# A change to a kernel

A Trainium2 kernel in raw Bass. Each change is traced through the code before it is run; then its result is given, and at the end why.

## The inputs

From the reference program:

~~~python
D_MODEL = 1024
BATCH = 1
SEQ = 256
DEPTH = 1
N_HEADS = 8
QK_NOPE_DIM = 64
QK_ROPE_DIM = 32
V_HEAD_DIM = 64
Q_LORA_RANK = 256
KV_LORA_RANK = 256
ROPE_THETA = 10000.0
ATTN_WIDTH = N_HEADS * V_HEAD_DIM
Q_BLOCK = 128
FOURIER_GROUPS = 8
FOURIER_GROUP_DIM = 64
FOURIER_WIDTH = FOURIER_GROUPS * FOURIER_GROUP_DIM
N_BRANCHES = 2
N_EXPERT_GROUPS = 4
EXPERTS_PER_GROUP = 8
N_EXPERTS = N_EXPERT_GROUPS * EXPERTS_PER_GROUP
TOP_K_INNER = 2
D_EXPERT = 256
N_ADA = 6
EPS = 1e-6
IN_SIZES = (Q_LORA_RANK, KV_LORA_RANK, QK_ROPE_DIM, FOURIER_WIDTH, N_BRANCHES * D_MODEL)
IN_SPLITS = tuple(int(v) for v in np.cumsum(IN_SIZES)[:-1])
IN_COLS = int(sum(IN_SIZES))
DEPTH_2 = 2
GRID_W = 64
CTX_LEN = 256
HEAD_DIM = 64
NA_HEADS = D_MODEL // 2 // HEAD_DIM
NA_WIN_ROWS = 8
NA_WIN_COLS = 16
DIFF_HEAD_DIM = 64
DIFF_V_DIM = 2 * DIFF_HEAD_DIM
DIFF_HEADS = D_MODEL // 2 // DIFF_V_DIM
NA_WIDTH = NA_HEADS * HEAD_DIM
DIFF_QK_WIDTH = DIFF_HEADS * 2 * DIFF_HEAD_DIM
N_MOD = 9
def setup_inputs(seed=0):
    out = dict(first_inputs(seed))
    for name, value in second_inputs(seed + 1).items():
        if name != "x":
            out[name + "_2"] = value
    return out
def setup_inputs(seed=0):
    import zlib
    import numpy as np
    out = dict(_drawn_inputs(seed))
    spreads = {}
    factors = {'g_norm_mix': 8.0,
     'g_q_lat': 8.0,
     'g_kv_lat': 8.0,
     'b_gates': 8.0,
     'g_norm_ffn': 2.821,
     'b_router_group': 6.133,
     'b_router_expert': 8.0,
     'na_rpb_2': 6.134}
    for name, (base, spread) in spreads.items():
        noise = np.random.default_rng([zlib.crc32(name.encode()), seed]).standard_normal(out[name].shape)
        drawn = base * np.exp(spread * noise) if base else spread * noise
        out[name] = __import__('jax').numpy.asarray(drawn.astype(out[name].dtype))
    for name, factor in factors.items():
        out[name] = (out[name] * factor).astype(out[name].dtype)
    return out
~~~

## The kernel

This version passes the check below. Parts that the changes do not touch are left out, as marked.

~~~python
import concourse.bass as bass
from concourse import mybir
from contextlib import ExitStack
import numpy as np
P = 128
D = 1024
KD = D // P
S = 256
TB = S // P
EPS = 1e-6
H1, NOPE, ROPE, VD = 8, 64, 32, 64
QKD = NOPE + ROPE
LORA = 256
KL = LORA // P
NG, NE8 = 4, 8
NEXP = NG * NE8
FU = 256
D_FF = 2816
FF_UNITS = D_FF // FU
NA_H, DF_H, HD = 8, 4, 64
NKT = 2 * TB
GRID = 64
LAM_INIT = 0.2
NEG = -1e30
PAGE = 2048
SLOTS = 3
UNIT_PAGES = 3
MSLOTS = 2
ADA, FIN, MOD0, MOD1 = 0, 48, 64, 136
NMOD = 208
_o = 0
VCOL = {}
# ... lines 33 to 36 left out
NVEC = _o
# ... lines 38 to 45 left out
NPAGES = _n
MOD_AT, _n = {}, 0
for _name, _c in (("first", 8), ("gates", 13), ("moe", NEXP), ("ctx_ff", FF_UNITS), ("ff00", FF_UNITS),
                  ("mixer", 1), ("ff01", FF_UNITS), ("ff10", FF_UNITS), ("cin", 6)):
    MOD_AT[_name] = _n
    _n += _c
NMODP = _n
assert 2 * NMODP == NMOD
MOE_ADA = (FIN + 16) // 2 - MOD_AT["moe"]
MOE_CTX = MOE_ADA + 10
assert 2 * (MOD_AT["moe"] + MOE_CTX - 1) >= MOD0 + 16
def build(nc, pages, mpages, acts, vecs, mbias, small):
    f32, f32r, bf16, i32 = mybir.dt.float32, mybir.dt.float32r, mybir.dt.bfloat16, mybir.dt.int32
    ALU, ACT, AX = mybir.AluOpType, mybir.ActivationFunctionType, mybir.AxisListType
    ctx = ExitStack()
    with ctx:
        def sb(name, shape, dt=f32):
            return ctx.enter_context(nc.sbuf_tensor(name, shape, dt))
        sems = {}
        def sem(name):
            if name not in sems:
                sems[name] = ctx.enter_context(nc.semaphore(name))
            return sems[name]
        raw = sb("raw", [P, SLOTS, PAGE])
        WH = sb("WH", [P, SLOTS, PAGE], f32r)
        WL = sb("WL", [P, SLOTS, PAGE], f32r)
        mraw = sb("mraw", [P, MSLOTS, PAGE])
        MACC = sb("MACC", [P, 2, 2, FU])
        HT = sb("HT", [P, KD, S])
        CT = sb("CT", [P, KD, S])
        YH = sb("YH", [P, KD, S], f32r)
        YL = sb("YL", [P, KD, S], f32r)
        YCH = sb("YCH", [P, KD, S], f32r)
        YCL = sb("YCL", [P, KD, S], f32r)
        XR = sb("XR", [P, KD, S])
        RT = sb("RT", [P, 2 * S])
        NA_ = sb("NA_", [P, KD])
        HG = sb("HG", [P, KD])
        MODT = sb("MODT", [P, NMOD, 2])
        MB = sb("MB", [P, NMOD, 2])
        V = sb("V", [P, NVEC])
        CA = sb("CA", [P, KD, 3])
        EPSC = sb("EPSC", [P, 1])
        ONES = sb("ONES", [P, P])
        ZW = sb("ZW", [P, P], bf16)
        SIL = sb("SIL", [P, 2, S])
        HH = sb("HH", [P, 2, S], f32r)
        HL = sb("HL", [P, 2, S], f32r)
        IDENT = sb("IDENT", [P, P])
        ROTB = sb("ROTB", [P, P])
        WRT = sb("WRT", [P, KD, NG + NEXP])
        BRT = sb("BRT", [P, NG + NEXP])
        REV = sb("REV", [P, NE8])
        INVF = sb("INVF", [QKD, 1])
        CTf = CT[:].rearrange("p k t -> p (k t)")
        DFTS = CTf[:, 0:1024].rearrange("p (t c n) -> p t c n", t=TB, c=2)
        DFTD = CTf[:, 1024:1280].rearrange("p (c n) -> p c n", c=2)
        WKR = CTf[:, 1280:1536].rearrange("p (k n) -> p k n", k=KD)
        ROTA = CTf[0:QKD, 1536:1536 + QKD]
        BTN = 5
        BT0 = CTf[:, 0:BTN * 6 * GRID].rearrange("p (h r c) -> p h r c", h=BTN, r=6)
        MASK = sb("MASK", [P, GRID])
        LAMT = sb("LAMT", [P, 8])
        ST = sb("ST", [P, 32])
        R = sb("R", [P, 11008])
        def reg(off, *dims, parts=P):
            n = int(np.prod(dims))
            v = R[0:parts, off:off + n]
            names = "abcd"[:len(dims)]
            if len(dims) == 1:
                return v
            return v.rearrange(f"p ({' '.join(names)}) -> p {' '.join(names)}",
                               **{names[i]: dims[i] for i in range(1, len(dims))})
        G = reg(0, 16, S)
        QK = reg(4096, 9, S, parts=QKD)
        POSI = reg(4096, S, parts=QKD).bitcast(i32)
        ANG = reg(4352, 2, S, parts=QKD)
        AK = reg(4864, 2, S, parts=QKD)
        U2 = reg(4096, TB, 2, 512)
        KH = reg(6400, H1, S, parts=QKD)
        QL = reg(6400, 4, S)
        V1 = reg(8448, TB, H1 * VD)
        FT = reg(9472, 4, S)
        LAMV = reg(9472, 4, HD)
        CSA = reg(10496, 2, S, parts=QKD)
        P1 = XR[:, 0:4, :].rearrange("p (a b) t -> p a b t", a=2)
        PT1 = XR[:, 4:8, :].rearrange("p (a b) t -> p a b t", a=2)
        RW = reg(4096, 8, 80)
        COMBT = reg(4096 + 640, S, parts=NEXP)
        CMASK = reg(4096 + 896, S, parts=NEXP)
        QA = reg(0, 4, S)
        KA = reg(1024, 4, 2 * S)
        VA = reg(3072, NKT, 512)
# ... lines 139 to 141 left out
        CSB = reg(10368, 2, S)
        MG = XR[:, 4:8, :]
        CG = reg(0, KD, S)
        UU = reg(2048, KD, S + 2)
        VV = reg(4112, KD, S)
        BV = reg(6160, KD, S)
        def bias_of(h):
            return BT0[:, h, :, :] if h < BTN else BT1[:, h - BTN, :, :]
        PS = [ctx.enter_context(nc.psum_tensor(f"bank{b}", [P, 512], f32)) for b in range(8)]
        ACC, GU, MODB, MISC = (0, 1, 2, 3), (4, 5), 6, 7
        slot = [sem(f"page_in_{i}") for i in range(SLOTS)]
        mslot = [sem(f"mod_page_in_{i}") for i in range(MSLOTS)]
        s_hi = sem("page_hi")
        s_lo = sem("page_lo")
        s_page = sem("page_used")
        s_macc = sem("mod_summed")
        s_modp = sem("mod_product")
        s_tile = sem("tile_done")
        s_fa = sem("act_read_tile")
        s_fd = sem("dve_read_tile")
        s_modev = sem("mod_taken")
        s_hid = sem("hid_done")
        s_hx = sem("hid_step")
        s_mx = sem("mod_step")
        s_silu = sem("silu_done")
        s_sq = sem("norm_squares")
        s_rt, s_ri, s_xr, s_yf, s_y = (sem("norm_root"), sem("norm_coef"), sem("norm_scaled"), sem("norm_result"),
                                         sem("norm_split"))
        s_ac, s_dc = sem("act_chain"), sem("dve_chain")
# ... lines 171 to 191 left out
        PA = PAGE_AT
        def sums(name, page):
            tile(name, 4, ACC, "dve", page=lambda i: page if i == 3 else None)
# ... lines 195 to 238 left out
        NA_N = NA_H * TB
# ... lines 240 to 253 left out
        DF_N = DF_H * TB
# ... lines 255 to 278 left out
        prev_free, last = {}, {}
# ... lines 280 to 283 left out
        def bank(name, i=0):
            return PS[tiles[name, i][0]]
        def opened(pe, name, i=0):
            if prev_free[name, i] is not None:
                pe.wait_ge(*prev_free[name, i])
            return bank(name, i)
        def filled(eng, name, i=0):
            eng.wait_ge(*tiles[name, i][1])
            return bank(name, i)
        OPERANDS = {"y": (YH, YL), "yc": (YCH, YCL)}
        NORMS = [
# ... lines 295 to 307 left out
        NCH = 4
        SPLITS = [sum(1 for x in NORMS[:n] if x[1] in OPERANDS) for n in range(len(NORMS) + 1)]
        N_SMALL, N_MID = 12, 4
        PASSES, _u = {}, 0
        for name, n, src, routed, acc, parts in (
                ("moe", NEXP, "y", True, "acc_moe", ((MOE_ADA, (0,)), (MOE_CTX - MOE_ADA, (1, 2)), (NEXP - MOE_CTX, (1, 2)))),
                ("ctx_ff", FF_UNITS, "yc", False, "acc_ctx", ((2, (1,)), (FF_UNITS - 2, (1,)))),
                ("ff00", FF_UNITS, "y", False, "acc_00", ((2, (1,)), (FF_UNITS - 2, (1,)))),
                ("ff01", FF_UNITS, "y", False, "acc_01", ((FF_UNITS, (1,)),)),
                ("ff10", FF_UNITS, "y", False, "acc_10", ((FF_UNITS, (1,)),)),
# ... lines 318 to 337 left out
        def _(sp):
            def page(p, i=0):
                if p >= SLOTS:
                    sp.wait_ge(s_lo, i * 2 * UNIT_PAGES + (p + 1 - SLOTS))
                sp.dma_start(raw[:, p % SLOTS, :], pages[i * 2 * UNIT_PAGES + p]).then_inc(slot[p % SLOTS], 16)
            def mod_page(m, i=0):
                if m >= MSLOTS:
                    sp.wait_ge(s_macc, i * 2 + (m + 1 - MSLOTS))
                sp.dma_start(mraw[:, m % MSLOTS, :], mpages[i * 2 + m]).then_inc(mslot[m % MSLOTS], 16)
            for m in range(MOD_AT["gates"]):
                mod_page(m)
# ... lines 349 to 372 left out
                    def unit(u, i, vectors, name=name):
                        for q in range(UNIT_PAGES):
                            page(PA[name] + UNIT_PAGES * u + q, i)
                        if vectors:
                            mod_page(MOD_AT[name] + u, i)
                    units(sp, PASSES[name][6], unit)
        @block.gpsimd
        def _(pool):
            def rest(p, i=0):
                pool.wait_ge(s_hi, i * SLOTS + (p + 1))
                nc.gpsimd.tensor_tensor(WL[:, p % SLOTS, :], raw[:, p % SLOTS, :], WH[:, p % SLOTS, :].bitcast(f32),
                                        ALU.subtract).then_inc(s_lo, 1)
            with pool.Fori(0, NPAGES // SLOTS) as i:
                for q in range(SLOTS):
                    rest(q, i)
            for p in range(NPAGES // SLOTS * SLOTS, NPAGES):
                rest(p)
        @block.tensor
        def _(pe):
            mm = nc.tensor.matmul
            def mm3(out, w, x, start, stop):
                mm(out, w[0], x[0], start=start, stop=False, skip_group_check=True)
                mm(out, w[0], x[1], start=False, stop=False, skip_group_check=True)
                return mm(out, w[1], x[0], start=False, stop=stop, skip_group_check=True)
            def mm3x(out, x, w, start, stop):
                mm(out, x[0], w[0], start=start, stop=False, skip_group_check=True)
                mm(out, x[1], w[0], start=False, stop=False, skip_group_check=True)
                return mm(out, x[0], w[1], start=False, stop=stop, skip_group_check=True)
            def arrived(p, i=0):
                pe.wait_ge(s_lo, i * 2 * UNIT_PAGES + (p + 1))
                return WH[:, p % SLOTS, :], WL[:, p % SLOTS, :]
            def shaped(pair, pattern, **sizes):
                return [x.rearrange(pattern, **sizes) for x in pair]
            def mod_product(m, i=0, nv=1):
                pe.wait_ge(s_macc, i * 2 + (m + 1))
                if m:
                    pe.wait_ge(s_modev, i * 2 + m)
                for b in range(2):
                    for vi in range(nv):
                        last = mm(PS[MODB][:, 2 * b + vi:2 * b + vi + 1], MACC[:, m % 2, vi, b * P:(b + 1) * P],
                                  ONES[:, 0:1], start=True, stop=True, skip_group_check=True)
                last.then_inc(s_modp, 1)
            def norm(n):
                ps = opened(pe, f"ss{n}")
                for k in range(KD):
                    if k % 2 == 0:
                        pe.wait_ge(s_sq, NCH * n + k // 2 + 1)
                    last = mm(ps[:, 0:S], ONES[:], XR[:, k, :], start=(k == 0), stop=(k == KD - 1))
                last.then_inc(s_tile, 1)
            def y_ready(n, k=KD - 1):
                pe.wait_ge(s_y, NCH * SPLITS[n] + k // 2 + 1)
            def linear(p, ps, x, ready=None, k_tiles=KD, wcol=FU, off=0, inc=True):
                w = shaped([a[:, 0:k_tiles * wcol] for a in arrived(p)], "p (k n) -> p k n", k=k_tiles)
                for b in range(2):
                    c = off + b * P
                    for k in range(k_tiles):
                        if ready is not None and b == 0 and k % 2 == 0:
                            ready(k)
                        last = mm3(ps[:, b * S:(b + 1) * S], [a[:, k, c:c + P] for a in w], [a[:, k, :] for a in x],
                                   k == 0, k == k_tiles - 1)
                if inc:
                    last.then_inc(s_page, 1)
                return last
            Y, YC = (YH, YL), (YCH, YCL)
# ... lines 437 to 465 left out
                    def down(b, j):
                        return mm3(PS[ACC[b // 2]][:, (b % 2) * S:(b % 2 + 1) * S],
                                   [a[:, j, b * P:(b + 1) * P] for a in w], (HH[:, j, :], HL[:, j, :]), False, True)
# ... lines 469 to 483 left out
            def before(name):
                last_read.clear()
                for b in range(8):
                    last_read[b] = None
                for key in order:
                    if key[0] == name:
                        break
                    if key[0] != "ss2":
                        last_read[tiles[key][0]] = tiles[key][2]
            pe.wait_ge(sem("ones"), 1)
            for m in range(MOD_AT["gates"]):
                mod_product(m)
            norm(0)
            linear(PA["win_q"], opened(pe, "q"), Y, ready=lambda k: y_ready(0, k))
            linear(PA["win_kv"], opened(pe, "kv"), Y)
            pe.wait_ge(sem("in_small"), 16 * N_SMALL)
            pe.wait_ge(s_yf, NCH)
            ps = opened(pe, "kr")
            for k in range(KD):
                last = mm(ps[NOPE:QKD, 0:S], WKR[:, k, :], XR[:, k, :], start=(k == 0), stop=(k == KD - 1))
            last.then_inc(s_tile, 1)
            for q in range(2):
# ... lines 506 to 508 left out
            for t in range(2):
                for k in range(KL):
                    last = mm(ps[:, t * S:(t + 1) * S], ONES[:], XR[:, t * KL + k, :], start=(k == 0), stop=(k == KL - 1))
            last.then_inc(s_tile, 1)
            m = MOD_AT["gates"]
# ... lines 514 to 551 left out
            for t in range(5):
                n = 512 if t < 4 else S
                ps = opened(pe, "rot", t)
                mm(ps[0:QKD, 0:n], ROTA[:], QKf[:, t * 512:t * 512 + n], start=True, stop=True).then_inc(s_tile, 1)
            mod_product(m)
            def scores1(h):
                ps = opened(pe, f"s{h}")
                if h == 0:
                    pe.wait_ge(sem("rope1"), 1)
                for qb in range(TB):
                    last = mm(ps[:, qb * S:(qb + 1) * S], QK[:, h, qb * P:(qb + 1) * P], KH[:, h, :],
                              start=True, stop=True)
                last.then_inc(s_tile, 1)
            def turn1(h):
                ps = opened(pe, f"pt{h}")
                pe.wait_ge(sem("pn1"), h + 1)
                for kb in range(TB):
                    for qb in range(TB):
                        last = nc.tensor.transpose(ps[:, kb * S + qb * P:kb * S + (qb + 1) * P],
                                                   P1[:, h % 2, qb, kb * P:(kb + 1) * P], IDENT[:])
                last.then_inc(s_tile, 1)
            def pv1(h):
                if h % 2 == 0:
                    opened(pe, f"o{h // 2}")
                ps = bank(f"o{h // 2}")
                pe.wait_ge(sem("pt1"), h + 1)
                o = VD * (h % 2)
                for kb in range(TB):
                    last = mm(ps[o:o + VD, 0:S], V1[:, kb, h * VD:(h + 1) * VD], PT1[:, h % 2, kb, :],
                              start=(kb == 0), stop=(kb == TB - 1), skip_group_check=True)
                return last
# ... lines 583 to 619 left out
            norm(1)
            pe.wait_ge(s_yf, 2 * NCH)
            ps = opened(pe, "rt")
            for t in range(TB):
# ... lines 624 to 632 left out
            def context_norm():
                norm(2)
                pe.wait_ge(*tiles["ss2", 0][2])
# ... lines 636 to 646 left out
            def keys(nm, base):
                for q in range(2):
                    for c, x in ((0, Y), (1, YC)):
                        linear(base + q, opened(pe, f"{nm}{q}", c), x, inc=(c == 1))
            def values(nm, base):
                for q in range(2):
                    w = shaped(arrived(base + q), "p (k n) -> p k n", k=KD)
                    for c, x in ((0, Y), (1, YC)):
                        ps = opened(pe, f"{nm}{q}", c)
                        for t in range(TB):
                            for k in range(KD):
                                last = mm3x(ps[:, t * S:(t + 1) * S], [a[:, k, t * P:(t + 1) * P] for a in x],
                                            [a[:, k, :] for a in w], k == 0, k == KD - 1)
                    last.then_inc(s_page, 1)
            values("va", PA["proj_a"] + 2)
            for q in range(2):
                linear(PA["proj_a"] + 4 + q, opened(pe, "qa", q), Y)
            def turn2(name, semn, a, src):
                ps = opened(pe, name)
                pe.wait_ge(sem(semn), a + 1)
                for kt in range(NKT):
                    last = nc.tensor.transpose(ps[:, kt * P:(kt + 1) * P], src[:, kt * P:(kt + 1) * P], IDENT[:])
                last.then_inc(s_tile, 1)
            for a in range(NA_N + 1):
                if a < NA_N:
# ... lines 672 to 677 left out
                    mm(ps[:, :], QA[o:o + HD, h // 2, qb * P:(qb + 1) * P], KA[o:o + HD, h // 2, :],
                       start=True, stop=True).then_inc(s_tile, 1)
                if a >= 1:
                    b = a - 1
# ... lines 682 to 706 left out
            for a in range(DF_N + 1):
                if a < DF_N:
# ... lines 709 to 711 left out
                    for mp in range(2):
                        o = HD * mp
                        ps = opened(pe, f"sd{2 * a + mp}")
                        mm(ps[:, :], QA[o:o + HD, h, qb * P:(qb + 1) * P], KA[o:o + HD, h, :],
                           start=True, stop=True).then_inc(s_tile, 1)
                if a >= 1:
                    b = a - 1
# ... lines 719 to 727 left out
            for t in range(2):
                ps = opened(pe, "sssub", t)
                pe.wait_ge(sem("sub_sq"), t + 1)
                mm(ps[:, :], ONES[:], XR[:, 2 * t:2 * t + 2, :].rearrange("p a t -> p (a t)"),
                   start=True, stop=True).then_inc(s_tile, 1)
            for q in range(4):
                ps = opened(pe, "aout", q)
# ... lines 735 to 758 left out
        def _(act):
            f = nc.scalar.activation
            chain = [0]
            def link(ins):
                chain[0] += 1
                ins.then_inc(s_ac, 1)
                act.wait_ge(s_ac, chain[0])
            def free(ins, name, i=0):
                assert tiles[name, i][2][0] is s_fa or tiles[name, i][2][0] == s_fa
                ins.then_inc(s_fa, 1)
            def norm(n, src_ready=None):
                norm_squares(n, src_ready)
                norm_result(n)
            def norm_squares(n, src_ready=None):
                src = NORMS[n][0]
                if n:
                    act.wait_ge(s_yf, NCH * n)
                    act.wait_ge(s_y, NCH * SPLITS[n])
                for c in range(NCH):
                    if src_ready is not None:
                        src_ready(c)
                    f(XR[:, 2 * c:2 * c + 2, :], src[:, 2 * c:2 * c + 2, :], ACT.Square).then_inc(s_sq, 1)
            def norm_result(n):
                src, dst, _, _, sc, sh, vi = NORMS[n]
                ps = filled(act, f"ss{n}")
                free(f(RT[:, 0:S], ps[:, 0:S], ACT.Sqrt, bias=EPSC[:, 0:1], scale=1.0 / D), f"ss{n}")
                out = HT if dst == "h" else XR
                for c in range(NCH):
                    act.wait_ge(s_xr, NCH * n + c + 1)
                    for k in (2 * c, 2 * c + 1):
                        if sh is None:
                            last = f(out[:, k, :], XR[:, k, :], ACT.Copy, scale=NA_[:, k:k + 1])
                        else:
                            last = f(out[:, k, :], XR[:, k, :], ACT.Identity, scale=NA_[:, k:k + 1],
                                     bias=MODT[:, sh + k, vi:vi + 1])
                    last.then_inc(s_yf, 1)
            def split(p, i=0):
                if p >= SLOTS:
                    act.wait_ge(s_page, i * 2 * UNIT_PAGES + (p + 1 - SLOTS))
                act.wait_ge(slot[p % SLOTS], i * (2 * UNIT_PAGES // SLOTS * 16) + 16 * (p // SLOTS + 1))
                f(WH[:, p % SLOTS, :], raw[:, p % SLOTS, :], ACT.Copy).then_inc(s_hi, 1)
            at = [0]
            def after(p):
                while at[0] <= min(p + SLOTS, NPAGES - 1):
                    split(at[0])
                    at[0] += 1
            def ff_pass(name, between=()):
                p0, u0, n, src, routed, acc, parts = PASSES[name]
                assert at[0] == p0 + SLOTS
                def unit(u, i, vectors):
                    p = p0 + UNIT_PAGES * u
                    for j in range(2):
                        act.wait_ge(s_page, i * 2 * UNIT_PAGES + (p + j + 1))
                        f(SIL[:, j, :], PS[GU[j]][:, 0:S], ACT.Silu).then_inc(s_silu, 1)
                        if p + j + SLOTS < NPAGES:
                            split(p + j + SLOTS, i)
                    if p + 2 + SLOTS < NPAGES:
                        split(p + 2 + SLOTS, i)
                units(act, parts, unit, between)
                at[0] = p0 + UNIT_PAGES * n + SLOTS
            def soft_exp(out, ps, bias, total):
                return f(out, ps, ACT.Exp, bias=bias, accum_out=total)
            for dst, src, s_in in ((V[:], vecs, "in_vecs"), (HT[:], acts[0], "in_x"), (MB[:], mbias, "in_mb")):
                act.dma_start(dst, src).then_inc(sem(s_in), 16)
            act.wait_ge(sem("in_vecs"), 16)
            f(CA[:].rearrange("p k v -> p v k"), V[:, VCOL["c"]:VCOL["c"] + 24].rearrange("p (v k) -> p v k", v=3),
              ACT.Silu).then_inc(sem("silu_c"), 1)
            for dst, src, s_in in ((POSI, small["pos"].partition_broadcast(QKD), "in_small"),
                                   (INVF[:], small["invf"], "in_small"), (WKR, small["wkr"], "in_small"),
                                   (ROTA, small["rota"], "in_small"), (IDENT[:], small["ident"], "in_small"),
                                   (DFTD, small["dftd"], "in_small"), (DFTS, small["dfts"], "in_small"),
                                   (WRT[:], small["wrt"], "in_small"),
                                   (BRT[:], small["brt"].partition_broadcast(P), "in_small"),
                                   (MASK[:], small["mask"], "in_small"),
                                   (REV[:], small["rev"].partition_broadcast(P), "in_small"),
                                   (LAMV, small["lam"].partition_broadcast(P), "in_small")):
                act.dma_start(dst, src).then_inc(sem(s_in), 16)
            act.wait_ge(sem("eps"), 1)
            act.wait_ge(sem("in_x"), 16)
            norm_squares(0)
            after(-1)
            norm_result(0)
            ps = filled(act, "q")
            free(f(QL[:, 0:KL, :], ps[:, :].rearrange("p (a t) -> p a t", a=2), ACT.Copy), "q")
            after(PA["win_q"])
            ps = filled(act, "kv")
            free(f(QL[:, KL:2 * KL, :], ps[:, :].rearrange("p (a t) -> p a t", a=2), ACT.Copy), "kv")
            after(PA["win_kv"])
            ps = filled(act, "kr")
            free(f(QK[NOPE:QKD, 8, :], ps[NOPE:QKD, 0:S], ACT.Copy), "kr")
            act.wait_ge(s_fa, tiles["kv", 0][2][1])
            act.wait_ge(s_y, NCH)
            f(XR[:, 0:4, :], QL, ACT.Square).then_inc(sem("lat_sq"), 1)
            ps = filled(act, "sslat")
            free(f(RT[:, :], ps[:, :], ACT.Sqrt, bias=EPSC[:, 0:1], scale=1.0 / LORA), "sslat")
            after(PA["win_f"])
            after(PA["win_f"] + 1)
# ... lines 856 to 873 left out
            def exp1(h):
                act.wait_ge(sem("mx1"), h + 1)
                ps = bank(f"s{h}")
                for qb in range(TB):
                    c = 4 * (h % 2) + qb
                    last = soft_exp(P1[:, h % 2, qb, :], ps[:, qb * S:(qb + 1) * S], ST[:, c:c + 1], ST[:, c + 2:c + 3])
                last.then_inc(sem("exp1"), 1)
            def copy1(h):
                ps = filled(act, f"pt{h}")
                f(PT1[:, h % 2, :, :], ps[:, :].rearrange("p (a t) -> p a t", a=2), ACT.Copy).then_inc(sem("pt1"), 1)
            for h in range(H1 + 1):
                if h < H1:
# ... lines 886 to 890 left out
            def residual_chunk(name, page=None):
                def wait(c):
                    act.wait_ge(s_fd, tiles[name, c][2][1])
                    if page is not None and c < NCH - 1:
                        after(page + c)
                return wait
# ... lines 897 to 904 left out
            def context_squares():
                act.wait_ge(sem("in_ctx"), 16)
                norm_squares(2)
# ... lines 908 to 914 left out
            for dst, src in ((BT0, small["bt"][:, 0:BTN]), (BT1, small["bt"][:, BTN:]), (CSB, small["csb"]),
                             (ROTB[:], small["rotb"])):
                act.dma_start(dst, src).then_inc(sem("in_mid"), 16)
            def two(ps):
                return ps[:, :].rearrange("p (a t) -> p a t", a=2)
            def queries(kind, base):
                for q in range(2):
                    free(f(QA[:, 2 * q:2 * q + 2, :], two(filled(act, f"q{kind}", q)), ACT.Copy, scale=HD ** -0.5),
                         f"q{kind}", q)
                    after(base + q)
            def key_half(nm, i, q, c):
                free(f(KA[:, 2 * q:2 * q + 2, c * S:(c + 1) * S], two(filled(act, nm, i)), ACT.Copy), nm, i)
# ... lines 927 to 967 left out
            for t in range(2):
                act.wait_ge(s_fd, tiles[f"od{2 * t + 1}", 0][2][1])
                if t == 0:
                    act.wait_ge(sem("na_split"), 1)
                f(XR[:, 2 * t:2 * t + 2, :], MG[:, 2 * t:2 * t + 2, :], ACT.Square).then_inc(sem("sub_sq"), 1)
            for t in range(2):
                ps = filled(act, "sssub", t)
# ... lines 975 to 992 left out
            norm(11, residual_chunk("acc_11"))
            act.wait_ge(s_yf, NCH * 12)
            act.dma_start(small["out"], XR[:]).then_inc(sem("stored"), 16)
            act.wait_ge(sem("stored"), 16)
        @block.vector
        def _(dve):
            v = nc.vector
            chain = [0]
            def link(ins):
                chain[0] += 1
                ins.then_inc(s_dc, 1)
                dve.wait_ge(s_dc, chain[0])
            def free(ins, name, i=0):
                assert tiles[name, i][2][0] == s_fd
                ins.then_inc(s_fd, 1)
            def vec(name, k, n=1):
                return V[:, VCOL[name] + k:VCOL[name] + k + n]
            def two(ps):
                return ps[:, :].rearrange("p (a t) -> p a t", a=2)
            def mod_sum(m, vectors, i=0):
                w = mraw[:, m % 2, :].rearrange("p (k n) -> p k n", k=KD)
                dve.wait_ge(mslot[m % 2], i * 16 + 16 * (m // 2 + 1))
                for k in range(KD):
                    if k:
                        dve.wait_ge(s_mx, i * 2 * (KD - 1) + ((KD - 1) * m + k))
                    for slot_v, vi in enumerate(vectors):
                        out, c = MACC[:, m % 2, slot_v, :], CA[:, k, vi:vi + 1]
                        if k == 0:
                            last = v.tensor_scalar(out, w[:, k, :], c, None, ALU.mult)
                        else:
                            last = v.scalar_tensor_tensor(out=out, in0=w[:, k, :], scalar=c, in1=out,
                                                          op0=ALU.mult, op1=ALU.add)
                    last.then_inc(s_mx if k < KD - 1 else s_macc, 1)
            def mod_take(m, i=0, nv=1):
                dve.wait_ge(s_modp, i * 2 + (m + 1))
                cols = (lambda x: x[:, bass.ds(i * 4 + 2 * m, 2), 0:nv]) if not isinstance(i, int) else \
                    (lambda x: x[:, 2 * m:2 * m + 2, 0:nv])
                v.tensor_tensor(cols(MODT), PS[MODB][:, 0:4].rearrange("p (b v) -> p b v", v=2)[:, :, 0:nv], cols(MB),
                                ALU.add).then_inc(s_modev, 1)
            def mod_step(m, vectors=(1,), i=0):
                mod_sum(m, vectors, i)
                mod_take(m - 1, i, len(vectors))
            def norm(n):
                src, dst, gname, goff, sc, sh, vi = NORMS[n]
                if n:
                    dve.wait_ge(s_yf, NCH * n)
                if sc is None:
                    v.tensor_copy(NA_[:], vec(gname, goff, KD)).then_inc(sem("norm_gain"), 1)
                else:
                    v.scalar_tensor_tensor(out=NA_[:], in0=MODT[:, sc:sc + KD, vi], scalar=1.0,
                                           in1=vec(gname, goff, KD), op0=ALU.add, op1=ALU.mult)\
                        .then_inc(sem("norm_gain"), 1)
                dve.wait_ge(sem("norm_gain"), n + 1)
                dve.wait_ge(*tiles[f"ss{n}", 0][2])
                v.reciprocal(RT[:, 0:S], RT[:, 0:S]).then_inc(s_ri, 1)
                dve.wait_ge(s_ri, n + 1)
                for c in range(NCH + 2):
                    if c < NCH:
                        v.tensor_tensor(XR[:, 2 * c:2 * c + 2, :], src[:, 2 * c:2 * c + 2, :],
                                        RT[:, 0:S].unsqueeze(1).broadcast_to([P, 2, S]), ALU.mult).then_inc(s_xr, 1)
                    if c >= 2 and dst in OPERANDS:
                        dve.wait_ge(s_yf, NCH * n + c - 1)
                        k = slice(2 * c - 4, 2 * c - 2)
                        split(XR[:, k, :], OPERANDS[dst], k).then_inc(s_y, 1)
            def split(x, pair, k):
                link(v.tensor_copy(pair[0][:, k, :], x))
                return v.tensor_tensor(pair[1][:, k, :], x, pair[0][:, k, :].bitcast(f32), ALU.subtract)
            def residual(name, coef):
                dst, col = coef
                for q in range(4):
                    ps = filled(dve, name, q)
                    for b in range(2):
                        k = 2 * q + b
                        last = v.scalar_tensor_tensor(out=dst[:, k, :], in0=ps[:, b * S:(b + 1) * S], scalar=col(k),
                                                      in1=dst[:, k, :], op0=ALU.mult, op1=ALU.add)
                    free(last, name, q)
            def modcol(c, vi=0):
                return lambda k: MODT[:, c + k, vi:vi + 1]
            def half_gate(c, vi=0):
                link(v.tensor_scalar(HG[:], MODT[:, c:c + KD, vi], 0.5, None, ALU.mult))
                return lambda k: HG[:, k:k + 1]
            def ff_pass(name, between=()):
# ... lines 1075 to 1077 left out
                def mask(e):
                    v.tensor_scalar(CMASK, COMBT, IDENT[0:NEXP, bass.ds(e, 1)], None, ALU.mult)\
                        .then_inc(sem("cmask"), 1)
                if routed:
                    mask(0)
                def unit(u, i, vectors):
                    U = u0 + u
                    for j in range(2):
                        done = [hx0 + steps * (2 * u + j)]
                        def step(ins):
                            done[0] += 1
                            ins.then_inc(s_hx, 1)
                            dve.wait_ge(s_hx, i * 4 * steps + done[0])
# ... lines 1091 to 1099 left out
                    if vectors:
                        mod_step(MOD_AT[name] + u, vectors, i)
                units(dve, parts, unit, between)
                hx[0] += steps * 2 * n
            hx = [0]
            v.memset(EPSC[:], EPS).then_inc(sem("eps"), 1)
            v.memset(ZW[:], 0.0)
            v.memset(SIL[:, 0, :], 0.0).then_inc(s_hid, 1)
            v.memset(SIL[:, 1, :], 0.0).then_inc(s_hid, 1)
            v.memset(MACC[:], 0.0)
            v.memset(ONES[:], 1.0).then_inc(sem("ones"), 1)
            dve.wait_ge(sem("ones"), 1)
            dve.wait_ge(sem("in_mb"), 16)
            dve.wait_ge(sem("in_vecs"), 16)
            dve.wait_ge(sem("silu_c"), 1)
            mod_sum(0, (0,))
            for m in range(1, MOD_AT["gates"]):
                mod_step(m, (0,))
            mod_take(MOD_AT["gates"] - 1)
            dve.wait_ge(s_modev, MOD_AT["gates"])
            norm(0)
            dve.wait_ge(sem("in_small"), 16 * N_SMALL)
            for t in range(2):
                link(v.tensor_tensor(LAMV[:, 2 * t, :], LAMV[:, 2 * t, :], LAMV[:, 2 * t + 1, :], ALU.mult))
            v.tensor_reduce(LAMT[:, 0:2], LAMV[:, 0:4:2, :], AX.X, ALU.add).then_inc(sem("lam_dot"), 1)
            link(v.tensor_copy(AK[:, 0, :], POSI))
            link(v.tensor_scalar(ANG[:, 0, :], AK[:, 0, :], INVF[:, 0:1], None, ALU.mult))
            link(v.tensor_copy(ANG[:, 1, :], ANG[:, 0, :]))
            MAGIC = 1.5 * 2.0 ** 23
            link(v.tensor_scalar(AK[:, 0, :], ANG[:, 0, :], 1.0 / (2.0 * np.pi), 0.25, ALU.mult, ALU.add))
# ... lines 1130 to 1143 left out
            PI = float(np.nextafter(np.float32(np.pi), np.float32(0)))
# ... lines 1145 to 1150 left out
            for half in range(2):
# ... lines 1152 to 1156 left out
                k = slice(2 * half, 2 * half + 2)
                split(QL[:, k, :], OPERANDS["yc"], k).then_inc(sem("lat_n"), 1)
            m = MOD_AT["gates"]
            mod_sum(m, (0,))
# ... lines 1161 to 1186 left out
            mod_step(MOD_AT["moe"] - 1, (0,))
            v.tensor_copy(KH[NOPE:QKD, :, :], QK[NOPE:QKD, 8:9, :].broadcast_to([ROPE, H1, S])).then_inc(sem("rope1"), 1)
            def max1(h):
                ps = filled(dve, f"s{h}")
                c = 4 * (h % 2)
                v.tensor_reduce(ST[:, c:c + 2], two(ps), AX.X, ALU.max, negate=True).then_inc(sem("mx1"), 1)
            def norm1(h):
                c = 4 * (h % 2)
                dve.wait_ge(sem("exp1"), h + 1)
                link(v.reciprocal(ST[:, c + 2:c + 4], ST[:, c + 2:c + 4]))
                v.tensor_tensor(P1[:, h % 2, :, :], P1[:, h % 2, :, :],
                                ST[:, c + 2:c + 4].unsqueeze(2).broadcast_to([P, TB, S]), ALU.mult)\
                    .then_inc(sem("pn1"), 1)
# ... lines 1200 to 1226 left out
            for q in range(4):
                dve.wait_ge(*tiles["brf", q][2])
                k = slice(2 * q, 2 * q + 2)
                link(v.tensor_tensor(G[:, k, :], G[:, k, :], G[:, 8 + 2 * q:10 + 2 * q, :], ALU.add))
                split(G[:, k, :], OPERANDS["yc"], k).then_inc(sem("merged"), 1)
            dve.wait_ge(s_modev, MOD_AT["moe"] - 1)
            residual("wout", (HT, modcol(ADA + 16)))
            norm(1)
            LG = RW[:, 0, 0:2 * 36].rearrange("p (t n) -> p t n", t=TB)
            def rw(i, *dims, off=0):
                n = int(np.prod(dims))
                a = RW[:, i, off:off + n]
                if len(dims) == 2:
                    return a.rearrange("p (a b) -> p a b", a=dims[0])
                if len(dims) == 3:
                    return a.rearrange("p (a b c) -> p a b c", a=dims[0], b=dims[1])
                return a
            def over(x, n):
                return x.unsqueeze(2).broadcast_to([P, TB, n])
# ... lines 1246 to 1319 left out
            def maxa(a):
                h, qb = a // TB, a % TB
                ps = filled(dve, f"sa{a}")
                c = 4 * (a % 2)
                link(v.tensor_tensor(ps[:, 0:S].rearrange("p (r c) -> p r c", c=GRID),
                                     ps[:, 0:S].rearrange("p (r c) -> p r c", c=GRID),
                                     bias_of(h)[:, 2 - 2 * qb:6 - 2 * qb, :], ALU.add))
                v.tensor_reduce(ST[:, c:c + 1], ps[:, :], AX.X, ALU.max, negate=True).then_inc(sem("mx2"), 1)
            def norma(a):
                c = 4 * (a % 2)
                dve.wait_ge(sem("exp2"), a + 1)
                link(v.reciprocal(ST[:, c + 2:c + 3], ST[:, c + 2:c + 3]))
                v.tensor_scalar(P2[:, a % 2, 0, :], P2[:, a % 2, 0, :], ST[:, c + 2:c + 3], None, ALU.mult)\
                    .then_inc(sem("pn2"), 1)
# ... lines 1334 to 1353 left out
            v.memset(ST[:, 31:32], 0.0).then_inc(sem("rope2"), 1)
            split(XR[:, 0:4, :], OPERANDS["y"], slice(0, 4)).then_inc(sem("na_split"), 1)
            def maxd(a):
                for mp in range(2):
                    ps = filled(dve, f"sd{2 * a + mp}")
                    c = 4 * (a % 2) + mp
                    v.tensor_reduce(ST[:, c:c + 1], ps[:, :], AX.X, ALU.max, negate=True).then_inc(sem("mx3"), 1)
            def normd(a):
                c = 4 * (a % 2)
                dve.wait_ge(sem("exp3"), 2 * a + 2)
                link(v.reciprocal(ST[:, c + 2:c + 4], ST[:, c + 2:c + 4]))
                link(v.tensor_tensor(ST[:, c + 3:c + 4], ST[:, c + 3:c + 4], LAMT[:, 4:5], ALU.mult))
                link(v.tensor_scalar(P2[:, a % 2, 1, :], P2[:, a % 2, 1, :], ST[:, c + 3:c + 4], None, ALU.mult))
                v.scalar_tensor_tensor(out=P2[:, a % 2, 0, :], in0=P2[:, a % 2, 0, :], scalar=ST[:, c + 2:c + 3],
                                       in1=P2[:, a % 2, 1, :], op0=ALU.mult, op1=ALU.subtract)\
                    .then_inc(sem("pn3"), 1)
# ... lines 1370 to 1378 left out
            for t in range(2):
# ... lines 1380 to 1382 left out
                link(v.scalar_tensor_tensor(out=MG[:, k, :], in0=MG[:, k, :], scalar=LAMT[:, 5:6], in1=two(RT),
                                            op0=ALU.mult, op1=ALU.mult))
                split(MG[:, k, :], OPERANDS["y"], slice(4 + 2 * t, 6 + 2 * t)).then_inc(sem("sub_norm"), 1)
            residual("aout", (HT, modcol(MOD0 + 40)))
            norm(7)
# ... lines 1388 to 1410 left out
            for q in range(4):
# ... lines 1412 to 1414 left out
                dve.wait_ge(*tiles["cb", q][2])
                split(BV[:, k, :], OPERANDS["yc"], k).then_inc(sem("bv_done"), 1)
                if q < 2:
                    mod_step(MOD_AT["cin"] + 4 + q)
# ... lines 1419 to 1425 left out
def _page_k(w):
    k, n = w.shape
    return w.reshape(k // P, P, n // FU, FU).transpose(2, 1, 0, 3).reshape(n // FU, P, PAGE)
def _ff_pages(g, u, d):
    n = g.shape[1] // FU
    gu = np.stack([g.reshape(KD, P, n, 2, P), u.reshape(KD, P, n, 2, P)], axis=4)
    gu = gu.transpose(2, 3, 1, 0, 4, 5).reshape(n, 2, P, PAGE)
    dn = d.reshape(n, 2, P, D).transpose(0, 2, 1, 3).reshape(n, 1, P, PAGE)
    return np.concatenate([gu, dn], axis=1)
def _cols(x):
    return np.ascontiguousarray(x, dtype=np.float32).reshape(-1, P).T
def kernel(**inputs):
# ... lines 1438 to 1440 left out
    pg = np.zeros((NPAGES, P, PAGE), np.float32)
    def put(name, x, at=0, width=PAGE):
        p = PAGE_AT[name] + at
        pg[p:p + len(x), :, 0:width] = x
# ... lines 1445 to 1458 left out
    def ff(name, units):
        put(name, units.reshape(-1, P, PAGE))
# ... lines 1461 to 1477 left out
    def tokens(x):
        return x.reshape(S, KD, P).transpose(2, 1, 0)
# ... lines 1480 to 1500 left out
    ang = np.tile(np.repeat(ang, 2, axis=1), (1, 2)).T.astype(np.float64)
# ... lines 1502 to 1508 left out
    norm = 1.0 / np.sqrt(S * 64.0)
# ... lines 1510 to 1522 left out
    mask = np.tile(np.where(ok, f32(0), f32(NEG)), (2, 1)).astype(f32)
# ... lines 1524 to 1533 left out
    ap = {k: nc.dram_tensor(f"in_{k}", v.shape, mybir.dt.from_np(v.dtype), kind="ExternalInput").ap()
          for k, v in arrays.items()}
    out = nc.dram_tensor("out_0", (P, KD, S), mybir.dt.float32, kind="ExternalOutput").ap()
# ... lines 1537 to 1541 left out
~~~

## The check

Each version is built for the chip and then run in the instruction-level simulator with its race detector on. The run must end, and the outputs must be finite and agree with the reference within bounds. A version can fail by a data race, a semaphore race, a deadlock, NaN or inf, wrong values, a read of memory that it has not written, or a refusal by the build. The simulator fills memory that was never written with NaN and refuses most reads of bytes that still belong to an earlier tile.

## Change 1, to the kernel above

~~~diff
--- before.py
+++ after.py
@@ -149,6 +149,7 @@
             return BT0[:, h, :, :] if h < BTN else BT1[:, h - BTN, :, :]
         PS = [ctx.enter_context(nc.psum_tensor(f"bank{b}", [P, 512], f32)) for b in range(8)]
         ACC, GU, MODB, MISC = (0, 1, 2, 3), (4, 5), 6, 7
+        ROWB = (4, 5)
         slot = [sem(f"page_in_{i}") for i in range(SLOTS)]
         mslot = [sem(f"mod_page_in_{i}") for i in range(MSLOTS)]
         s_hi = sem("page_hi")
@@ -156,6 +157,7 @@
         s_page = sem("page_used")
         s_macc = sem("mod_summed")
         s_modp = sem("mod_product")
+        s_row = sem("mod_row_copied")
         s_tile = sem("tile_done")
         s_fa = sem("act_read_tile")
         s_fd = sem("dve_read_tile")
@@ -412,6 +414,24 @@
                         last = mm(PS[MODB][:, 2 * b + vi:2 * b + vi + 1], MACC[:, m % 2, vi, b * P:(b + 1) * P],
                                   ONES[:, 0:1], start=True, stop=True, skip_group_check=True)
                 last.then_inc(s_modp, 1)
+            def row_sum(m):
+                if m == 0:
+                    pe.wait_ge(sem("silu_c"), 1)
+                pe.wait_ge(mslot[m % MSLOTS], 16 * (m // MSLOTS + 1))
+                if m >= 2:
+                    pe.wait_ge(s_row, m - 1)
+                w = mraw[:, m % MSLOTS, :].rearrange("p (k n) -> p k n", k=KD)
+                for k in range(KD):
+                    last = mm(PS[ROWB[m % 2]][0:1, 0:FU], CA[:, k, 0:1], w[:, k, :], start=(k == 0), stop=(k == KD - 1))
+                last.then_inc(s_macc, 1)
+            def row_product(m):
+                pe.wait_ge(s_row, m + 1)
+                if m:
+                    pe.wait_ge(s_modev, m)
+                for b in range(2):
+                    last = mm(PS[MODB][:, 2 * b:2 * b + 1], MACC[0:1, m % 2, 0, b * P:(b + 1) * P],
+                              ONES[0:1, 0:1], start=True, stop=True, skip_group_check=True)
+                last.then_inc(s_modp, 1)
             def norm(n):
                 ps = opened(pe, f"ss{n}")
                 for k in range(KD):
@@ -492,8 +512,12 @@
                         last_read[tiles[key][0]] = tiles[key][2]
             pe.wait_ge(sem("ones"), 1)
             for m in range(MOD_AT["gates"]):
-                mod_product(m)
-            norm(0)
+                row_sum(m)
+                if m:
+                    row_product(m - 1)
+                if m == 1:
+                    norm(0)
+            row_product(MOD_AT["gates"] - 1)
             linear(PA["win_q"], opened(pe, "q"), Y, ready=lambda k: y_ready(0, k))
             linear(PA["win_kv"], opened(pe, "kv"), Y)
             pe.wait_ge(sem("in_small"), 16 * N_SMALL)
@@ -779,9 +803,13 @@
                         src_ready(c)
                     f(XR[:, 2 * c:2 * c + 2, :], src[:, 2 * c:2 * c + 2, :], ACT.Square).then_inc(s_sq, 1)
             def norm_result(n):
-                src, dst, _, _, sc, sh, vi = NORMS[n]
+                norm_root(n)
+                norm_shift(n)
+            def norm_root(n):
                 ps = filled(act, f"ss{n}")
                 free(f(RT[:, 0:S], ps[:, 0:S], ACT.Sqrt, bias=EPSC[:, 0:1], scale=1.0 / D), f"ss{n}")
+            def norm_shift(n):
+                src, dst, _, _, sc, sh, vi = NORMS[n]
                 out = HT if dst == "h" else XR
                 for c in range(NCH):
                     act.wait_ge(s_xr, NCH * n + c + 1)
@@ -836,8 +864,20 @@
             act.wait_ge(sem("eps"), 1)
             act.wait_ge(sem("in_x"), 16)
             norm_squares(0)
+            act.wait_ge(sem("ones"), 1)
+            for m in range(MOD_AT["gates"]):
+                act.wait_ge(s_macc, m + 1)
+                if m >= 2:
+                    act.wait_ge(s_modp, m - 1)
+                f(MACC[0:1, m % 2, 0, :], PS[ROWB[m % 2]][0:1, 0:FU], ACT.Copy).then_inc(s_row, 1)
+                if m == 2:
+                    norm_root(0)
+                if m == MOD_AT["gates"] - 2:
+                    split(at[0])
+                    at[0] += 1
+            act.wait_ge(sem("norm_gain"), 1)
+            norm_shift(0)
             after(-1)
-            norm_result(0)
             ps = filled(act, "q")
             free(f(QL[:, 0:KL, :], ps[:, :].rearrange("p (a t) -> p a t", a=2), ACT.Copy), "q")
             after(PA["win_q"])
@@ -1033,9 +1073,13 @@
                 mod_sum(m, vectors, i)
                 mod_take(m - 1, i, len(vectors))
             def norm(n):
-                src, dst, gname, goff, sc, sh, vi = NORMS[n]
                 if n:
                     dve.wait_ge(s_yf, NCH * n)
+                norm_gain(n)
+                norm_coef(n)
+                norm_split(n, NCH)
+            def norm_gain(n):
+                src, dst, gname, goff, sc, sh, vi = NORMS[n]
                 if sc is None:
                     v.tensor_copy(NA_[:], vec(gname, goff, KD)).then_inc(sem("norm_gain"), 1)
                 else:
@@ -1043,13 +1087,18 @@
                                            in1=vec(gname, goff, KD), op0=ALU.add, op1=ALU.mult)\
                         .then_inc(sem("norm_gain"), 1)
                 dve.wait_ge(sem("norm_gain"), n + 1)
+            def norm_coef(n):
                 dve.wait_ge(*tiles[f"ss{n}", 0][2])
                 v.reciprocal(RT[:, 0:S], RT[:, 0:S]).then_inc(s_ri, 1)
                 dve.wait_ge(s_ri, n + 1)
+            def norm_scaled(n, c):
+                v.tensor_tensor(XR[:, 2 * c:2 * c + 2, :], NORMS[n][0][:, 2 * c:2 * c + 2, :],
+                                RT[:, 0:S].unsqueeze(1).broadcast_to([P, 2, S]), ALU.mult).then_inc(s_xr, 1)
+            def norm_split(n, chunks):
+                dst = NORMS[n][1]
                 for c in range(NCH + 2):
-                    if c < NCH:
-                        v.tensor_tensor(XR[:, 2 * c:2 * c + 2, :], src[:, 2 * c:2 * c + 2, :],
-                                        RT[:, 0:S].unsqueeze(1).broadcast_to([P, 2, S]), ALU.mult).then_inc(s_xr, 1)
+                    if c < chunks:
+                        norm_scaled(n, c)
                     if c >= 2 and dst in OPERANDS:
                         dve.wait_ge(s_yf, NCH * n + c - 1)
                         k = slice(2 * c - 4, 2 * c - 2)
@@ -1112,12 +1161,14 @@
             dve.wait_ge(sem("in_mb"), 16)
             dve.wait_ge(sem("in_vecs"), 16)
             dve.wait_ge(sem("silu_c"), 1)
-            mod_sum(0, (0,))
-            for m in range(1, MOD_AT["gates"]):
-                mod_step(m, (0,))
-            mod_take(MOD_AT["gates"] - 1)
+            norm_coef(0)
+            for c in range(NCH):
+                norm_scaled(0, c)
+            for m in range(MOD_AT["gates"]):
+                mod_take(m)
             dve.wait_ge(s_modev, MOD_AT["gates"])
-            norm(0)
+            norm_gain(0)
+            norm_split(0, 0)
             dve.wait_ge(sem("in_small"), 16 * N_SMALL)
             for t in range(2):
                 link(v.tensor_tensor(LAMV[:, 2 * t, :], LAMV[:, 2 * t, :], LAMV[:, 2 * t + 1, :], ALU.mult))
~~~

### Trace

1. The hunks in order:
 - `ROWB = (4, 5)` names PSUM banks 4 and 5, and `s_row` is a new semaphore.
 - PE gains `row_sum(m)`: 8 matmuls from `CA` and `mraw` into one partition of bank 4 or 5, incrementing `s_macc`. It also gains `row_product(m)`: two matmuls from one row of `MACC` into bank 6, incrementing `s_modp`.
 - The PE prologue replaces `mod_product` and `norm(0)` with these two, and places `norm(0)` inside trip m=1.
 - ACT splits `norm_result` into `norm_root` and `norm_shift`.
 - The ACT prologue copies rows into `MACC` (incrementing `s_row`), with `norm_root(0)` at m=2, one `split` at m=6, then a wait on `norm_gain`.
 - DVE divides `norm` into four helpers.
 - The DVE prologue drops eight `mod_sum` calls and keeps eight `mod_take` calls, with `norm_coef(0)` and the scaling first.

2. Mod page supply. `MOD_AT["gates"]` is 8, since "first" has 8 pages. SP waits `s_macc >= m - 1` for m >= 2. Page 2 goes into slot 0 after `s_macc` is 1, which `row_sum(0)` posts on its last matmul. The Trainium skill's TensorE page states that matmuls complete in program order, so all eight reads of slot 0 are over. Page 7 waits for 6, posted by `row_sum(5)`. PE waits `mslot[m % 2] >= 16*(m//2+1)`: 16, 16, 32, 32, up to 64. Supply is ordered.

3. Operands of the new matmuls. `CA[:, k, 0:1]` is [128,1] and `w[:, k, :]` is [128,256], both fp32; the output [1,256] lies within one bank, 1 KiB of 2 KiB. `CA` is written by ACT before `silu_c`, and `row_sum(0)` waits for it. `row_product` contracts over one partition: stationary [1,128], moving [1,1], output [128,1]. Both columns that `mod_take` reads, 0 and 2 of bank 6, are written. These shapes are legal.

4. Are banks 4 and 5 reused too early? `row_sum(2)` waits `s_row >= 1`, so the copy of row 0 from bank 4 is finished; `row_sum(7)` waits 6, the copy of row 5 from bank 5. After the loop `row_product(7)` waits `s_row >= 8`, so ACT has read every row before `linear` opens "q". The bank of `ss0` is set by left-out `tile` lines; a clash with bank 4 or 5 cannot be judged and is not assumed.

5. Is the `MACC` row hand-over ordered? ACT waits `ones`, which follows the memset of `MACC` on DVE's queue; the Trainium skill gives VectorE a strict FIFO queue. For m >= 2, ACT waits `s_modp >= m-1`: at m=2 this is 1, posted by `row_product(0)`, which read buffer 0. At m=7 it is 6, posted by `row_product(5)`, buffer 1. PE reads after `s_row >= m+1`. This hand-over is closed.

6. Can the prologue lock up on its own? PE runs sum 0, sum 1, product 0, norm 0, sum 2, product 1. Product 1 waits `s_modev >= 1`, posted by `mod_take(0)`, which DVE reaches after `norm_coef(0)`. That waits for `ss0` to be read by ACT's `norm_root(0)`, which comes after copy 2. Copy 2 needs `s_macc >= 3` (sum 2) and `s_modp >= 1` (product 0), both before product 1 on PE. `norm(0)` needs only `s_sq`, which ACT posts before its copy loop. DVE then scales, and takes 0 to 7 follow. ACT's `split(0)` at m=6 needs only the first weight page. No cycle appears here.

7. XR order. `norm_scaled(0, c)` overwrites the squares only after `norm_coef(0)`, whose wait on ACT's read of `ss0` implies the PE matmuls over XR ended. `norm_shift(0)` waits `s_xr` and `norm_gain >= 1`; `norm_gain(0)` sits after `dve.wait_ge(s_modev, MOD_AT["gates"])`, so `MODT` is complete. `norm_split(0, 0)` keeps the `s_yf` waits of 1 to 4. The order holds.

8. Removed block: which semaphores did the eight `mod_sum` calls advance? `last.then_inc(s_mx if k < KD - 1 else s_macc, 1)` gave 7 increments of `s_mx` and one of `s_macc` per page. `row_sum` replaces the `s_macc` one, so after page 7 `s_macc` is 8 as before. For `s_mx`, none of the added lines increments it. The earlier total was 56; now it stays 0.

9. Does a later wait rely on those 56? `mod_sum` itself is unchanged: `dve.wait_ge(s_mx, i * 2 * (KD - 1) + ((KD - 1) * m + k))`. After the latent norm, DVE reaches `m = MOD_AT["gates"]` and `mod_sum(m, (0,))`, that is m=8, i=0. At k=0 there is no wait; `tensor_scalar` posts `s_mx` = 1. At k=1 the wait is 7*8+1 = 57, and the value is 1. The remaining six increments of this page stand behind that wait on DVE's own queue. Could a left-out line supply 56? In the earlier version, page 8 at k=1 had exactly 56+1 from `mod_sum` alone, and the formula is built from that count; an extra source would have let the waits through early. The diff adds none. DVE stops for good.

10. Consequence elsewhere. PE's `mod_product` for page 8 waits `s_macc >= 9`, which DVE never posts; ACT in turn waits on tiles from PE and DVE. The final store into `small["out"]` is not reached. Could an earlier fault pre-empt it? `MACC[:, 0]` written by DVE at page 8, k=0 follows `s_modev >= 8`, hence after product 6 read it. The change of poster on `s_macc` from PE to DVE is ordered by the same wait. No printed line gives an earlier race.

11. Weighing: the prologue rearrangement checks out on printed lines, apart from the unseen bank of `ss0`, which is merely possible trouble. The `s_mx` shortfall of 56 is certain on every schedule. The forecast is a hang at the second step of `mod_sum(8)`, with DVE waiting for 57 while the semaphore holds 1.

Verdict before the run: it deadlocks (chance of passing: 3 in 100).

### Result

The version deadlocked.

~~~text
DeadlockException: Deadlock detected!
simulate(): machine quiescent with 21 timeline(s) still parked — deadlock:
  core 0 I-10985: parked on SemWait { wait: SyncWait { sync_type: semaphore, id: 117, ant_name: Some("mod_step"), wait_mode: sem_ge_imm, wait_value: Some(57), wait_reg: None }, receive_overhead_ns: 7 }
  core 0 I-1346: parked on SemWait { wait: SyncWait { sync_type: semaphore, id: 108, ant_name: Some("mod_summed"), wait_mode: sem_ge_imm, wait_value: Some(9), wait_reg: None }, receive_overhead_ns: 12 }
  core 0 I-82: parked on SemWait { wait: SyncWait { sync_type: semaphore, id: 108, ant_name: Some("mod_summed"), wait_mode: sem_ge_imm, wait_value: Some(9), wait_reg: None }, receive_overhead_ns: 0 }
[cut]
~~~

## Trying a fix

Steps 8 and 9 found this: `mod_step` is `s_mx`, and its wait for 57 is `mod_sum(8)` at k=1. The two printed waits on `mod_summed` for 9 follow, as step 10 says; the rest is cut. The threshold must count from `MOD_AT["gates"]`, the first page DVE sums.

~~~diff
--- before.py
+++ after.py
@@ -1055,5 +1055,5 @@
                 for k in range(KD):
                     if k:
-                        dve.wait_ge(s_mx, i * 2 * (KD - 1) + ((KD - 1) * m + k))
+                        dve.wait_ge(s_mx, i * 2 * (KD - 1) + ((KD - 1) * (m - MOD_AT["gates"]) + k))
                     for slot_v, vi in enumerate(vectors):
                         out, c = MACC[:, m % 2, slot_v, :], CA[:, k, vi:vi + 1]
~~~

Page 8 now waits for 1 to 7 and page 9 for 8 to 14, exactly what DVE has posted; the loop term with `i` keeps its stride of 14. The other counts, `s_macc`, `s_modp` and `s_modev`, still reach 8 in the prologue. The remaining risk is a fault hidden behind the hang: a left-out user of the old count, or the unseen bank of `ss0` clashing with banks 4 and 5. Both look unlikely. Chance of passing: 88 in 100.

The patched version passed the check.

The pass confirms that the shortfall in `s_mx` was the fault, and it showed no clash of `ss0` with banks 4 and 5; the patched version was not run on a chip. The patch cures: each step of `mod_sum` still waits for its predecessor, and PE keeps the moved work. One correction to the cause: "The two printed waits on `mod_summed` for 9 follow, as step 10 says" goes too far, since step 10 names only PE's wait.

## Why change 1 failed

The rule comes from the code: a wait with an absolute target is reached only if the increments posted, by whichever engine, still add up to that target. Before the change DVE called `mod_sum` for the pages from 0 on, in order, so the term `(KD - 1) * m` equalled what its own earlier calls had posted. A chip would hang as well, since no instruction supplies the missing increments (not run).

The trace in hindsight. The forecast was right. Steps 8 and 9 decided it, and they hold: they listed what the removed `mod_sum` calls posted and set that against the wait that remained. Step 10 named PE's wait for 9; the message shows two waits for 9, and the second, likely SP's load of page 10, was not named. Step 4 left the bank of `ss0` open because the `tile` lines are left out; the patched version keeps those matmuls and banks, so its pass settles that doubt for the check only. Step 9 ruled out a hidden poster by inference from the wait formula, and both results agree.

To carry over. When a change moves some early trips of a helper to another engine, list every semaphore the removed calls incremented. For each one, either let the new code post the same increments at a point that is safe for its waiters, as `row_sum` does for `s_macc`, or recompute every absolute wait target that counted them.
